# A change to a kernel

A Trainium2 kernel in raw Bass. Each change is traced through the code before it is run; then its result is given, and at the end why.

## The inputs

From the reference program:

~~~python
D_MODEL = 1024
BATCH = 1
SEQ = 512
DEPTH = 2
CHUNK = 64
Q_BLOCK = 128
N_BUCKETS = 32
MAX_DISTANCE = 128
EPS = 1e-6
A_HEADS = D_MODEL // 256
A_QK_DIM = 64
A_V_DIM = 2 * A_QK_DIM
A_WIDTH = A_HEADS * A_V_DIM
CONV_CH = D_MODEL // 2
CONV_WIDTH = 31
EVEN_IN = 3 * A_WIDTH + 2 * CONV_CH
GLA_HEADS = 4
GLA_KEY = D_MODEL // 2
GLA_VAL = D_MODEL
GLA_DK = GLA_KEY // GLA_HEADS
GLA_DV = GLA_VAL // GLA_HEADS
GATE_RANK = 16
GATE_TAU = 16.0
ODD_IN = 2 * GLA_KEY + 2 * GLA_VAL + GATE_RANK
PEER_HEADS = 8
N_KEYS = 128
N_EXPERTS = N_KEYS * N_KEYS
PEER_TOPK = 16
PEER_KEY_DIM = 256
PEER_HALF = PEER_KEY_DIM // 2
TOKEN_BLOCK = 128
kernel_name = "hybrid_diffattn_conformer_gla_peer"
_drawn_inputs = setup_inputs
def setup_inputs(seed: int = 0) -> dict:
    key = jax.random.key(seed)
    ks = iter(jax.random.split(key, 32))
    f32 = jnp.float32
    n_even = (DEPTH + 1) // 2
    n_odd = DEPTH // 2
    def nrm(shape, scale):
        return jax.random.normal(next(ks), shape, f32) * scale
    def gain(shape):
        return 1.0 + nrm(shape, 0.02)
    return {
        "x": nrm((BATCH, SEQ, D_MODEL), 1.0),
        "rel_bias": nrm((N_BUCKETS, A_HEADS), 0.1),
        "ln_mix": gain((DEPTH, D_MODEL)),
        "ln_ffn": gain((DEPTH, D_MODEL)),
        "even_w_in": nrm((n_even, D_MODEL, EVEN_IN), D_MODEL ** -0.5),
        "lam_q1": nrm((n_even, A_QK_DIM), 0.1),
        "lam_k1": nrm((n_even, A_QK_DIM), 0.1),
        "lam_q2": nrm((n_even, A_QK_DIM), 0.1),
        "lam_k2": nrm((n_even, A_QK_DIM), 0.1),
        "subln_g": gain((n_even, A_V_DIM)),
        "conv_w": nrm((n_even, CONV_WIDTH, CONV_CH), CONV_WIDTH ** -0.5),
        "conv_b": nrm((n_even, CONV_CH), 0.02),
        "conv_ln_g": gain((n_even, CONV_CH)),
        "conv_ln_b": nrm((n_even, CONV_CH), 0.02),
        "even_w_out": nrm((n_even, A_WIDTH + CONV_CH, D_MODEL), (A_WIDTH + CONV_CH) ** -0.5),
        "odd_w_in": nrm((n_odd, D_MODEL, ODD_IN), D_MODEL ** -0.5),
        "w_gate2": nrm((n_odd, GATE_RANK, GLA_KEY), GATE_RANK ** -0.5),
        "b_gate2": nrm((n_odd, GLA_KEY), 0.1),
        "gla_norm_g": gain((n_odd, GLA_DV)),
        "odd_w_out": nrm((n_odd, GLA_VAL, D_MODEL), GLA_VAL ** -0.5),
        "peer_w_query": nrm((DEPTH, D_MODEL, PEER_HEADS * PEER_KEY_DIM), D_MODEL ** -0.5),
        "peer_sub_keys": nrm((DEPTH, PEER_HEADS, 2, N_KEYS, PEER_HALF), PEER_HALF ** -0.5),
        "peer_u": nrm((DEPTH, N_EXPERTS, D_MODEL), D_MODEL ** -0.5),
        "peer_v": nrm((DEPTH, N_EXPERTS, D_MODEL), 0.25),
        "ln_final": gain((D_MODEL,)),
    }
def setup_inputs(seed=0):
    import zlib
    import numpy as np
    out = dict(_drawn_inputs(seed))
    spreads = {}
    factors = {'lam_q1': 63.302,
     'conv_ln_g': 2.825,
     'conv_ln_b': 3.035,
     'gla_norm_g': 14.551,
     'ln_final': 8.117,
     'ln_ffn': 3.034,
     'subln_g': 2.951}
    for name, (base, spread) in spreads.items():
        noise = np.random.default_rng([zlib.crc32(name.encode()), seed]).standard_normal(out[name].shape)
        drawn = base * np.exp(spread * noise) if base else spread * noise
        out[name] = __import__('jax').numpy.asarray(drawn.astype(out[name].dtype))
    for name, factor in factors.items():
        out[name] = (out[name] * factor).astype(out[name].dtype)
    return out
~~~

## The kernel

This version passes the check below. Parts that the changes do not touch are left out, as marked.

~~~python
import math
from contextlib import ExitStack
import numpy as np
import concourse.bass as bass
from concourse import mybir
F32 = mybir.dt.float32
BF16 = mybir.dt.bfloat16
U32 = mybir.dt.uint32
ALU = mybir.AluOpType
ACT = mybir.ActivationFunctionType
AX = mybir.AxisListType.X
P = 128
D = 1024
T = 512
KD = D // P
TT = T // P
# ... lines 17 to 31 left out
PH = 8
TOPK = 16
NK = 128
REL = 640
TPG = 4
NG = NK // TPG
STREAM = 2 * NK
RING = 8
CHK = 32
GT = 1
TD = T - GT * P
DT = TT - GT
NCK = TD // CHK
BT = 8
NB = TD // BT
# ... lines 47 to 55 stand in the diff
C_CONVB = C_CONVW + CT * TAPS
C_LNG = C_CONVB + CT
# ... lines 58 to 61 left out
K_ID = 0
# ... lines 63 to 70 left out
A_XS = 16384
A_PICK = 20480
A_X = A_PICK + 3 * TT * P
A_GR = A_X + 4096 + 3072 + 256
A_SMALL = A_GR + 2 * TPG * TD
A_RING = A_SMALL + 2176
ARENA = A_RING + NBUF * D
def build(nc, x_d, cols_d, const_d, hot_d, relb_d, wmix_d, wz_d, wg2_d, wq_d, u_d, ur0_d, ur1_d, v0_d, v1_d,
          gffn_d, lnf_d, out_d):
    gate_d = nc.dram_tensor("gate_scratch", [NG, P, NST, TPG * CHK], F32).ap()
    h_d = nc.dram_tensor("h_scratch", [NG, P, TPG * TD], F32).ap()
    ur_d, v_d = (ur0_d, ur1_d), (v0_d, v1_d)
    vr_d = [v.rearrange("n g (q d) -> (n g q) d", q=TPG) for v in v_d]
    skew_d = nc.dram_tensor("skew_scratch", [HEADS, P, REL], F32).ap()
    with ExitStack() as ctx:
        def sb(name, shape, dt=F32):
            return ctx.enter_context(nc.sbuf_tensor(name, shape, dt))
        def sem(name):
            return ctx.enter_context(nc.semaphore(name))
        x = sb("x_res", [P, TT, D])
        xnT = sb("xnT", [P, KD, T])
        xnh = sb("xnh", [P, KD, TD], BF16)
        xnl = sb("xnl", [P, KD, TD], BF16)
# ... lines 94 to 118 left out
        ps = ctx.enter_context(nc.psum_tensor("ps", [P, 8, 512], F32))
        def view(at, *shape):
            n = int(np.prod(shape))
            v = arena[:, at:at + n]
            if len(shape) == 1:
                return v
            names = "abcde"[:len(shape)]
            return v.rearrange(f"p ({' '.join(names)}) -> p {' '.join(names)}", **dict(zip(names[1:], shape[1:])))
# ... lines 127 to 131 left out
        ident = const[:, K_ID:K_ID + P]
# ... lines 133 to 139 left out
        xs = view(A_XS, TT, D)
        xg = xs[:, 0]
        hst = [view(A_XS + D + TPG * TD * s, TPG, TD) for s in range(2)]
        hsf = [view(A_XS + D + TPG * TD * s, TPG * TD) for s in range(2)]
        picks = view(A_PICK, 3, TT, P)
        pk = viewb(A_GR + TPG * TD, 4, TD)
        ring = [view(A_RING + D * s, D) for s in range(NBUF)]
# ... lines 147 to 183 left out
        sc2 = view(o + 2048, TT, 2, NK)
        cand = view(o + 3072, TT, CAND)
        cand2 = view(o + 3072 + TT * CAND, TT, CAND)
        gbc = view(o + 4096, D)
        eq = viewb(o + 3072, TT * TOPK, TOPK, 2)
        mul = viewb(o + 4096, TT * TOPK, TOPK, 2)
        half = viewb(o + 3072, TT * TOPK, TOPK // 2, 2)
        quarter = viewb(o + 3072 + 512, TT * TOPK, TOPK // 4, 2)
        eighth = viewb(o + 3072 + 768, TT * TOPK, TOPK // 8, 2)
        assert o + 5120 <= A_GR
        o = A_SMALL
        val = view(o, TT, 2, TOPK)
        idx = view(o + 128, TT, 2, TOPK)
        cval = view(o + 256, TT, TOPK)
        cidx = view(o + 320, TT, TOPK)
        rank = [view(o + 384 + 64 * s, TT * TOPK) for s in range(2)]
        ranks = view(o + 384, 2 * TT * TOPK)
        idx_2 = viewb(o + 512, 2, TT, TOPK, 2)
        rank_2 = viewb(o + 640, TT * TOPK, 2)
        ex = view(o + 512, TT * PH, TOPK)
        esm = view(o + 1024, TT * PH)
        erc = view(o + 1056, TT * PH)
        gt = view(o + 1088, TT, P)
        pos = [view(o + 1600 + 64 * s, TT * TOPK) for s in range(3)]
        eidx = view(o + 1792, P).bitcast(U32)
        hg = view(o + 1920, P)
        cf = view(o + 2048, P)
        assert o + 2176 <= A_RING
        gst = [xnT[:].rearrange("p k t -> p (k t)").rearrange("p (g q) -> p g q", g=NG), view(A_X, NG, TPG * CHK)]
        oh = viewb(A_X + 4096, 3, 2, BT * P)
# ... lines 214 to 224 stand in the diff
        rest_in = sem("rest_in")
        zeros_ready = sem("zeros_ready")
# ... lines 227 to 240 left out
        xs_ready = sem("xs_ready")
# ... lines 242 to 287 left out
        gelu_done = sem("gelu_done")
# ... lines 289 to 310 left out
        gat_in = [sem(f"gat_in{s}") for s in range(NBUF)]
        gat_free = sem("gat_free")
        hg_ready = sem("hg_ready")
# ... lines 314 to 330 left out
        after = [1, 0]
        @block.sync
        def _(sp):
# ... lines 334 to 356 left out
            def peer_loads(L):
                T0, G0 = STREAM * L, 2 * NG * L
                def head_load(h):
                    sp.wait_ge(s_done, h + (PH * L + 1))
# ... lines 361 to 367 left out
                for q in range(TPG):
                    sp.dma_start(raw[0][:, q], u_d[L, 0][:, q * D:(q + 1) * D]).then_inc(first_in[q], 16)
                sp.dma_start(rawf[1], u_d[L, 1]).then_inc(raw_in[1], 16)
                sp.dma_start(gbc, gffn_d[L]).then_inc(gbc_in, 16)
# ... lines 372 to 375 left out
                with sp.Fori(0, PH - 1) as h:
# ... lines 377 to 379 left out
                with sp.Fori(PH - 1, 2 * PH - 1) as h:
                    for s in range(2):
                        stream_load(u_d[L, h * 2 + (2 + s)], h * 2 + (2 + s), s)
                def gates_load(g, s):
# ... lines 384 to 389 stand in the diff
                gates_load(NG - 1, 1)
                stream_load(v_d[L][:, NG - 1], NG + 1, 1)
                for s in range(2):
                    sp.wait_ge(h_out[s], 16 * ((NG // 2 - 1) * (L + 1) + 1))
                with sp.Fori(0, NG // 2 - 1) as i:
# ... lines 395 to 404 left out
            skewed = bass.AP(skew_d.tensor, P - 1, [[REL - 1, P], [P * REL, HEADS], [1, T]])
# ... lines 406 to 413 left out
            sp.wait_ge(tile_used, STREAM + RING)
# ... lines 415 to 422 left out
            for tt in range(TT):
                sp.wait_ge(xs_ready, 4 * TT + tt + 1)
                sp.dma_start(out_d[tt * P:(tt + 1) * P], f_y[:, tt]).then_inc(y_out, 16)
            sp.wait_ge(y_out, 16 * TT)
# ... lines 427 to 447 stand in the diff
            act.sem_inc(gelu_done, 2)
            for s in range(2):
                act.dma_start(prime[s:s + 1], const_d[s:s + 1, 0:P]).then_inc(h_out[s], 16)
                act.dma_start(prime[2 + s:3 + s], const_d[s:s + 1, 0:P]).then_inc(g_out[s], 16)
            def norm_tile(k, tt):
# ... lines 453 to 456 left out
                act.activation((m_xs if k == 0 else xs)[:, tt], x[:, tt], ACT.Square, accum_out=ss[:, tt:tt + 1])
                act.drain()
                act.activation(std[:, tt:tt + 1], ss[:, tt:tt + 1], ACT.Sqrt, bias=epsc[:], scale=1.0 / D).then_inc(norm_std, 1)
# ... lines 460 to 560 left out
            def mixer1():
# ... lines 562 to 568 left out
                act.activation(g_z, ps[:, j % 2], ACT.Identity, bias=ident[:, RANK:RANK + 1]).then_inc(p_free, 1)
# ... lines 570 to 625 left out
            def arrival(L, n):
                return 16 * (16 * 2 * L + n // RING + 1 - (L + 1) * (n % RING == 0))
# ... lines 628 to 632 left out
            def peer(L):
                T0, G0 = STREAM * L, 2 * NG * L
                def ahead(n):
                    if n < TPG:
                        act.wait_ge(first_in[n], 16 * (L + 1))
                    split_hi(T0 + n, n % RING, arrival(L, n) if n >= TPG and n % TPG == 0 else None)
# ... lines 639 to 645 left out
                def tile(n, between=None):
                    c = n // TPG
# ... lines 648 to 659 stand in the diff
                    act.activation(qT.rearrange("p a b -> p (a b)"), ps[:, 2:4].rearrange("p a b -> p (a b)"),
                                   ACT.Copy).then_inc(q_out, 1)
                def scores_out(h):
                    act.wait_ge(s_done, h + (PH * L + 2))
                    act.wait_ge(topk_done, h + (PH * L + 1))
                    act.activation(sc.rearrange("p a s n -> p (a s n)"), ps[:, 4:6].rearrange("p a b -> p (a b)"),
                                   ACT.Copy).then_inc(s_out, 1)
                def gates_out(b):
                    c, at = b // 4, 2 + 2 * (b % 2)
                    act.wait_ge(g_built, NB * L + b + 3)
                    if b % 4 == 0:
                        act.wait_ge(g_out[c % 2], 16 * (NST // 2 * L + c // 2 + 1))
                    act.activation(gst[c % 2].rearrange("p g (q t) -> p (g q) t", q=TPG)[:, :, (b % 4) * BT:(b % 4 + 1) * BT],
                                   ps[:, at:at + 2].rearrange("p a (t n) -> p n (a t)", t=4),
                                   ACT.Copy).then_inc(g_read, 1)
                    if b % 4 == 3 and c < NST:
                        act.wait_ge(g_read, NB * L + b + 3)
                        act.dma_start(gate_d[:, :, c].rearrange("g p q -> p g q"), gst[c % 2]).then_inc(g_out[c % 2], 16)
                def high(k):
                    s = k % 2
                    act.wait_ge(cf_ready, NG * L + k + 1)
                    act.wait_ge(tile_used, T0 + NK + TPG * (k + 1))
                    act.activation(chi[s].rearrange("p a b -> p (a b)"), hst[s].rearrange("p a b -> p (a b)"),
                                   ACT.Copy).then_inc(chi_ready, 1)
                for n in range(NK):
                    if n < RING:
                        tile(n, {0: queries_out, 1: scores_out}.get(n))
                    else:
                        tile(n, {1: queries_out, 2: scores_out}.get(n % RING) if n < NK // 2 else None)
                    if B0 <= n < B0 + NB:
                        gates_out(n - B0)
                    if n >= TPG and n % TPG == 1 and n // TPG - 1 < NG - 2:
                        h_store(n // TPG - 1)
                    if n == NK // 2 + 4:
                        act.wait_ge(ge_sub, L + 1)
                        act.activation(ex, ex, ACT.Exp).then_inc(ge_exp, 1)
                    if n == NK // 2 + 7:
                        act.wait_ge(pick_tr, 3 * L + 1)
# ... lines 698 to 703 stand in the diff
                    if k:
                        high(k)
                    if k + 1 < NG:
                        for q in range(AHEAD - TPG if k == 0 else 0, TPG):
                            ahead(NK + TPG * (k + 1) + q)
                    if k == HG_GROUP:
                        act.wait_ge(hg_ready, L + 1)
                        act.activation(hg, hg, ACT.Gelu_apprx_tanh).then_inc(hg_act, 1)
# ... lines 712 to 718 left out
        def _(dve):
# ... lines 720 to 723 left out
            def norm_tile(k, tt):
# ... lines 725 to 727 left out
                dve.tensor_scalar((m_xs if k == 0 else xs)[:, tt], x[:, tt], rstd[:, tt:tt + 1], None, ALU.mult).then_inc(xs_ready, 1)
# ... lines 729 to 735 left out
            def norm_split(k, tt):
                norm_high(k, tt)
                if tt >= GT:
# ... lines 739 to 743 left out
                    dve.tensor_tensor(xnl[:, :, at], src, xnh[:, :, at], ALU.subtract).then_inc(xn_split, 1)
            outs = [0]
            def project_out(m):
                for step, (tt, dh) in enumerate(out_steps[m]):
# ... lines 748 to 751 left out
                    dve.tensor_tensor(xp, xp, ps[:, j % 2], ALU.add).then_inc(o_free, 1)
# ... lines 753 to 757 left out
            def mixer0():
# ... lines 759 to 765 left out
                dve.tensor_scalar(relb8[:], relb[:].unsqueeze(2).to_broadcast([32, HEADS, 32]), QK ** 0.5, None, ALU.mult).then_inc(prep, 1)
# ... lines 767 to 803 left out
                def logits(u):
# ... lines 805 to 807 left out
                    for s in range(2):
                        dve.tensor_tensor_reduce(m_e[u % 3][:, s, 0:n], ps[:, 2 + 2 * (u % 2) + s, 0:n], m_bias[:, h, T - n:T],
                                                 -(QK ** -0.5), 3e38, ALU.add, ALU.min, nmax[:, u, s:s + 1]).then_inc(l_read, 1)
                    dve.drain().then_inc(nm_ready, 1)
                def combine(u):
# ... lines 813 to 819 left out
                    dve.scalar_tensor_tensor(e1, e2, ratio[:, u:u + 1], e1, ALU.mult, ALU.add).then_inc(p_ready, 1)
                def values_out(u):
                    dve.wait_ge(ao_done, u + 1)
                    dve.tensor_scalar(m_ao[:, u // HEADS, (u % HEADS) * DV:(u % HEADS + 1) * DV], ps[:, 7, 0:DV],
                                      einv[:, u, 0:1], None, ALU.mult).then_inc(ao_out, 1)
                def scale_heads(tt):
                    for h in range(HEADS):
                        u = HEADS * tt + h
                        a = m_ao[:, tt, h * DV:(h + 1) * DV]
                        dve.tensor_scalar(a, a, hrstd[:, u:u + 1], None, ALU.mult).then_inc(heads_ready, 1)
# ... lines 830 to 834 left out
                dve.tensor_tensor(m_sig[:, 0], m_sig[:, 0], m_sig[:, 1], ALU.add).then_inc(conv_done, 1)
                for u in range(16):
                    combine(u)
                    if u == 0:
                        dve.wait_ge(st_done, 1)
                        for ct in range(CT):
                            dve.scalar_tensor_tensor(m_y[:, ct], ps[:, 7], -1.0 / (CT * P), m_y[:, ct],
                                                     ALU.mult, ALU.add).then_inc(yc_ready, 1)
# ... lines 843 to 846 left out
                    if u == 1:
# ... lines 848 to 851 left out
                        dve.tensor_tensor(m_sig[:, 2], m_sig[:, 2], m_sig[:, 3], ALU.add).then_inc(sq_sum, 1)
# ... lines 853 to 858 left out
                    if u == 5:
                        for ct in range(CT):
                            dve.tensor_tensor(m_y[:, ct], m_y[:, ct], m_rs, ALU.mult).then_inc(cn_ready, 1)
# ... lines 862 to 874 left out
            def mixer1():
                dve.wait_ge(lg_abs, 1)
                dve.tensor_tensor(g_nla, g_rl, g_ab, ALU.add).then_inc(nla_ready, 1)
                for tt in range(TT):
                    dve.wait_ge(p_free, U0 + 1 + TT + HEADS + TT + 1 + tt + 1)
                    dve.tensor_tensor(g_k[:, tt], g_k[:, tt], g_dec[:, tt], ALU.mult).then_inc(kdec_ready, 1)
                def states(n):
                    hp, i = n // TT, n % TT
                    dve.wait_ge(kv_done, n + 1)
                    for c in (2 * i, 2 * i + 1):
                        for h in (2 * hp, 2 * hp + 1):
# ... lines 886 to 888 left out
                            else:
                                dve.wait_ge(st_ready, 4 * n + h % 2 + (1 if c % 2 else -1))
                                dve.scalar_tensor_tensor(g_st[:, c, h], g_st[:, c - 1, h], dcy[:, h, c:c + 1], kv,
                                                         ALU.mult, ALU.add).then_inc(st_ready, 1)
                def gated_heads(tt):
                    dve.wait_ge(go_ss, HEADS * (tt + 1))
                    dve.wait_ge(p_free, U0 + 1 + TT + HEADS + TT + 1 + TT + 2 * TT + TT + tt + 1)
                    for b in range(2):
                        g = g_g[:, tt, b * 512:(b + 1) * 512]
                        dve.tensor_tensor(g, g, ps[:, 4 + 2 * (tt % 2) + b], ALU.mult).then_inc(go_out, 1)
                def scale_heads(tt):
# ... lines 900 to 904 left out
                    for h in range(HEADS):
                        g = g_g[:, tt, h * DVG:(h + 1) * DVG]
                        dve.tensor_scalar(g, g, hrstd[:, tt * HEADS + h:tt * HEADS + h + 1], None,
                                          ALU.mult).then_inc(heads_ready, 1)
# ... lines 909 to 929 left out
            def arrival(L, n):
                return 16 * (16 * 2 * L + n // RING + 1 - (L + 1) * (n % RING == 0))
            def split_lo(n, s, first):
# ... lines 933 to 935 left out
                dve.tensor_tensor(lo[:, s], raw[s // TPG][:, s % TPG], hi[:, s], ALU.subtract).then_inc(lo_ready, 1)
            def peer(L):
                T0, G0 = STREAM * L, 2 * NG * L
                def ahead(n):
                    if n < TPG:
                        dve.wait_ge(first_in[n], 16 * (L + 1))
                    split_lo(T0 + n, n % RING, arrival(L, n) if n >= TPG and n % TPG == 0 else None)
                norm_split(2 * L + 1, TT - 1)
                for n in range(AHEAD):
                    ahead(n)
# ... lines 946 to 969 stand in the diff
                    pairs = [(tt, s) for tt in range(TT) for s in range(2)]
# ... lines 971 to 977 stand in the diff
                        dve.max(val[:, tt, s, 0:8], sc[:, tt, s])
                    dve.drain()
                    for tt, s in pairs:
                        dve.max_index(idx[:, tt, s, 0:8].bitcast(U32), val[:, tt, s, 0:8], sc[:, tt, s])
                        dve.match_replace(sc2[:, tt, s], val[:, tt, s, 0:8], sc[:, tt, s], -3e38)
                    dots(1 if h else 0)
                    dve.drain()
                    for tt, s in pairs:
                        dve.max(val[:, tt, s, 8:16], sc2[:, tt, s])
                    dve.drain()
# ... lines 988 to 994 stand in the diff
                    dve.memset(cand[:, :, 64:80], -3e38)
                    for first, rows, width in ((0, 4, TOPK), (4, TOPK - 4, 4)):
# ... lines 997 to 999 left out
                        dve.tensor_tensor(cand[:, :, at:at + rows * width].rearrange("p t (a b) -> p t a b", a=rows),
                                          a, b, ALU.add)
                    dve.drain()
# ... lines 1003 to 1009 stand in the diff
                        dve.match_replace(cand2[:, tt], cval[:, tt, 0:8], cand[:, tt], -3e38)
                    dve.drain()
# ... lines 1012 to 1018 stand in the diff
                    dve.tensor_copy(picks[:, 2, :, h * TOPK:(h + 1) * TOPK], cval)
                    dve.drain()
                    ci = cidx.rearrange("p a k -> p (a k)").bitcast(U32)
                    side, shift, low = [p.bitcast(U32) for p in pos]
                    dve.tensor_scalar(side, ci, 6, None, ALU.logical_shift_right)
                    dve.drain()
                    dve.tensor_scalar(shift, side, -2.0, 4.0, ALU.mult, ALU.add)
                    dve.tensor_scalar(low, side, -12.0, 15.0, ALU.mult, ALU.add)
                    dve.drain()
# ... lines 1028 to 1034 stand in the diff
                    dve.tensor_copy(rank_2.rearrange("p a c -> p (a c)"), ranks.bitcast(U32))
                    dve.drain()
                    dve.tensor_tensor(eq, iota_2[:, 0:TOPK].unsqueeze(1).to_broadcast([P, TT * TOPK, TOPK, 2]),
                                      rank_2.unsqueeze(2).to_broadcast([P, TT * TOPK, TOPK, 2]), ALU.is_equal)
                    dve.drain()
                    dve.tensor_tensor(mul.rearrange("p (x k) r c -> p x k (r c)", x=2 * TT),
                                      eq.rearrange("p (x k) r c -> p x k (r c)", x=2 * TT),
                                      idx_2.rearrange("p s t r c -> p (s t) (r c)").unsqueeze(2)
                                      .to_broadcast([P, 2 * TT, TOPK // 2, 2 * TOPK]), ALU.mult)
                    ahead(RING * h + 13)
                    dve.drain()
                    for src, dst, n in ((mul, half, 8), (half, quarter, 4), (quarter, eighth, 2)):
                        dve.tensor_tensor(dst.rearrange("p a r c -> p a (r c)"), src[:, :, 0:n].rearrange("p a r c -> p a (r c)"),
                                          src[:, :, n:2 * n].rearrange("p a r c -> p a (r c)"), ALU.add)
                        dve.drain()
                    found = view(A_PICK, 2 * TT, P)[:, :, h * TOPK:(h + 1) * TOPK].rearrange("p x (k c) -> p x k c", c=2)
                    ends = eighth.rearrange("p (x k) r c -> p x k r c", x=2 * TT)
                    last = dve.tensor_tensor(found, ends[:, :, :, 0], ends[:, :, :, 1], ALU.add)
                    last.then_inc(topk_done, 1)
                    dve.drain()
# ... lines 1055 to 1060 stand in the diff
                top = pv[:, :, 0:1].to_broadcast([P, TT * PH, TOPK])
                dve.tensor_tensor(ex, pv, top, ALU.subtract).then_inc(ge_sub, 1)
                for n in range(6, 11):
                    ahead(NK // 2 + n)
                    if n < 9:
                        dots(2)
                dve.wait_ge(ge_exp, L + 1)
                dve.tensor_reduce(esm, ex, AX, ALU.add)
                dve.drain()
                dve.reciprocal(erc, esm)
                dve.drain()
                dve.tensor_tensor(gt.rearrange("p a (h k) -> p (a h) k", h=PH), ex,
# ... lines 1073 to 1078 stand in the diff
                dve.tensor_tensor(pk[:, 3], ps[:, 7, 0:TD], pk[:, 2], ALU.subtract)
                dve.wait_ge(pick_i, L + 1)
                dve.drain()
                def along(k, b):
                    v = pk[:, k, b * BT:(b + 1) * BT].rearrange("p (a c) -> p a c", c=2)
                    return v.unsqueeze(2).to_broadcast([P, BT // 2, P, 2])
                def hots(b):
                    hot = [oh[:, k, b % 2].rearrange("p (a n c) -> p a n c", n=P, c=2) for k in range(3)]
                    every = iota_2[:].unsqueeze(1).to_broadcast([P, BT // 2, P, 2])
                    dve.wait_ge(g_built, NB * L + b + 1)
# ... lines 1089 to 1091 left out
                    dve.tensor_tensor(hot[2], hot[1], along(3, b), ALU.mult)
                    dve.tensor_tensor(hot[1], hot[1], along(2, b), ALU.mult).then_inc(oh_ready, 1)
                def scale(k):
                    s, g = k % 2, (k + NG - 2) % NG
                    if k < 2:
                        dve.wait_ge(gelu_done, NK * L + TPG * (g + 1) + 2)
                    dve.wait_ge(gh_in[s], (32 * (NG // 2) - 16) * L + 16 + 32 * (k // 2))
                    h4 = hst[s].rearrange("p q (c t) -> p q c t", t=CHK)
                    early = h4[:, :, 0:NST]
                    dve.tensor_tensor(early, early, gr[s].rearrange("p c q t -> p q c t"), ALU.mult)
                    dve.wait_ge(g_read, NB * (L + 1) + 2)
                    for c in range(2):
                        late = h4[:, :, NST + c]
                        dve.tensor_tensor(late, late, gst[c][:, g].rearrange("p (q t) -> p q t", q=TPG), ALU.mult)
                    dve.drain().then_inc(cf_ready, 1)
# ... lines 1107 to 1113 stand in the diff
                    if n == NK - 4:
                        scale(0)
                    if n == NK - 2:
                        low(0)
                    if B0 <= n < B0 + NB:
# ... lines 1119 to 1124 stand in the diff
                dots(1)
                low(1)
                for k in range(NG):
                    if k > 1:
                        scale(k)
                        if k > HG_GROUP:
                            sums(1)
                        else:
                            dots(1)
                        low(k)
                    if 0 < k < NG - 1:
                        for q in range(TPG):
                            ahead(NK + TPG * (k + 1) + q)
                    if k < HG_GROUP:
# ... lines 1139 to 1150 stand in the diff
                for tt in range(GT, TT):
                    dve.wait_ge(out_done, DT * L + tt)
                    xp = x[:, tt].rearrange("p (a b) -> p a b", a=2)
                    dve.tensor_tensor(xp, xp, ps[:, 2 * tt:2 * tt + 2], ALU.add).then_inc(x_new, 1)
# ... lines 1155 to 1164 left out
            def closing(tt):
# ... lines 1166 to 1170 left out
                dve.scalar_tensor_tensor(f_y[:, tt], x[:, tt], rstd[:, tt:tt + 1], f_g, ALU.mult,
                                         ALU.mult).then_inc(xs_ready, 1)
# ... lines 1173 to 1177 left out
        def _(pe):
            pe.sem_inc(tile_used, RING)
# ... lines 1180 to 1183 left out
            def turned(k, tt):
# ... lines 1185 to 1190 left out
                pe.wait_ge(xs_ready, TT * k + tt + 1)
# ... lines 1192 to 1248 left out
            def mixer0():
# ... lines 1250 to 1280 left out
                for bank, c in zip(banks, (0, 2)):
                    first_half(bank, c, slice(T // 2, T)).then_inc(p_done, 1)
# ... lines 1283 to 1490 left out
            def peer(L):
# ... lines 1492 to 1497 left out
                halves = slice(0, T // 2), slice(T // 2, T)
                pe.wait_ge(wq_in, 16 * (PH * L + 1))
# ... lines 1500 to 1508 left out
                def tile(first, j):
                    n = first + (T0 + j)
                    pe.wait_ge(hi_ready, n + 1)
                    pe.wait_ge(lo_ready, n + 1)
                    pe.wait_ge(gelu_done, first + (NK * L + j + 1))
                    j %= RING
# ... lines 1515 to 1523 stand in the diff
                    for tt in range(TT):
                        for s in range(2):
# ... lines 1526 to 1531 left out
                for j in range(1, RING):
                    tile(0, j)
                for h in range(1, PH):
                    tile(h * RING, 0)
                    pe.wait_ge(wq_in, h * 16 + 16 * (PH * L + 1))
                    for s in range(2):
                        last = queries(s, slice(0, T))
                    last.then_inc(q_done, 1)
                    tile(h * RING, 1)
                    scores(h)
                    for j in range(2, RING):
                        tile(h * RING, j)
                for j in range(B0 - NK // 2):
                    tile(0, NK // 2 + j)
                    if j == RING - 1:
                        pe.wait_ge(topk_done, PH * (L + 1) + 1)
                        for k in range(2):
                            for tt in range(GT, TT):
                                last = pe.transpose(ps[:, 6 - k, (tt - GT) * P:(tt - GT + 1) * P], picks[:, k, tt], ident)
                            last.then_inc(pick_tr, 1)
                    if j == RING:
                        pe.wait_ge(ge_ready, L + 1)
                        for tt in range(GT, TT):
                            last = pe.transpose(ps[:, 7, (tt - GT) * P:(tt - GT + 1) * P], gt[:, tt], ident)
                        last.then_inc(pick_tr, 1)
                def batch(first, b):
                    n = first + (NB * L + b)
                    pe.wait_ge(oh_ready, n + 1)
                    pe.wait_ge(g_read, n + 1)
                    hot = [oh[:, k, b % 2].rearrange("p (a n c) -> p a n c", n=P, c=2) for k in range(3)]
                    for t in range(BT):
                        g = ps[:, 2 + 2 * (b % 2) + t // 4, (t % 4) * P:(t % 4 + 1) * P]
                        first, high, low = [k[:, t // 2, :, t % 2] for k in hot]
# ... lines 1565 to 1574 stand in the diff
                def products(s, q, tt, stop, start=False):
                    ch = chi[s][:, q, tt * P:(tt + 1) * P]
# ... lines 1577 to 1582 left out
                def group(i, s, opens=False):
                    pe.wait_ge(clo_ready, i * 2 + (NG * L + s + 3))
                    for q in range(TPG):
                        n = i * RING + (T0 + NK + TPG * s + q)
# ... lines 1587 to 1675 left out
~~~

## The check

Each version is built for the chip and then run in the instruction-level simulator with its race detector on. The run must end, and the outputs must be finite and agree with the reference within bounds. A version can fail by a data race, a semaphore race, a deadlock, NaN or inf, wrong values, a read of memory that it has not written, or a refusal by the build. The simulator fills memory that was never written with NaN and refuses most reads of bytes that still belong to an earlier tile.

## Change 1, to the kernel above

~~~diff
--- before.py
+++ after.py
@@ -47,9 +47,21 @@
 NBUF = 5
 NST = NCK - 2
 B0 = NK // 2 + 12
-HG_GROUP = 4
+HG_GROUP = 7
 CAND = 128
 AHEAD = 6
+EX = 32
+TU = TD - EX
+EXJ = P // EX
+EXK = TOPK // EXJ
+E_LO = P - EX
+U_JOBS = []
+for _h in range(4):
+    U_JOBS += [("main", _h * TOPK + _k) for _k in range(TOPK)] + [("extra", _h * EXK + _k) for _k in range(EXK)]
+U_JOBS += [("extra", 4 * EXK + _k) for _k in range((PH - 4) * EXK)]
+U_JOBS += [("main", 4 * TOPK + _k) for _k in range((PH - 4) * TOPK)]
+NU = len(U_JOBS)
+JOBS = NU + P
 C_GAIN = 0
 C_SUBG = C_GAIN + 4 * KD
 C_CONVW = C_SUBG + 1
@@ -214,11 +226,27 @@
         gr_at = [A_GR, A_GR + TPG * TD]
         gr = [view(at, NST, TPG, CHK) for at in gr_at]
         grf = [view(at, NST, TPG * CHK) for at in gr_at]
+        xg_ex = view(A_GR, D)
+        spare = [A_GR + NST * TPG * CHK, A_GR + TPG * TD + NST * TPG * CHK]
+        e_move = view(spare[0], EXJ - 1, PH * EXK).bitcast(U32)
+        eidx_ex = view(spare[0] + (EXJ - 1) * PH * EXK, PH * EXK).bitcast(U32)
+        hg_ex = view(spare[0] + EXJ * PH * EXK, PH * EXK)
+        act_ex = view(spare[1], EXJ, PH * EXK)
+        assert EXJ * PH * EXK + PH * EXK <= TPG * (TD - NST * CHK)
         c_at = [A_X + 4096, A_X + 4096 + TPG * TD]
         chi = [viewb(at, TPG, TD) for at in c_at]
         clo = [viewb(at + TPG * TD // 2, TPG, TD) for at in c_at]
         f_g = view(0, D)
         f_y = view(4096, TT, D)
+        xg_ex_in = sem("xg_ex_in")
+        e_ready_ex = sem("e_ready_ex")
+        shift_in = sem("shift_in")
+        hg_ex_ready = sem("hg_ex_ready")
+        hg_ex_act = sem("hg_ex_act")
+        act_ex_in = sem("act_ex_in")
+        coef_ex = sem("coef_ex")
+        coef_ex_tr = sem("coef_ex_tr")
+        h_ones = sem("h_ones")
         ident_in = sem("ident_in")
         cols_in = sem("cols_in")
         relb_in = sem("relb_in")
@@ -384,6 +412,7 @@
                     sp.dma_start(grf[s], gate_d[g]).then_inc(gh_in[s], 16)
                 for s in range(2):
                     sp.wait_ge(g_out[s], 16 * (NST // 2 * (L + 1) + 1))
+                sp.wait_ge(hg_ex_ready, L + 1)
                 gates_load(NG - 2, 0)
                 stream_load(v_d[L][:, NG - 2], NG, 0)
                 sp.wait_ge(g_read, NB * (L + 1) + 2)
@@ -427,21 +456,40 @@
         @block.gpsimd
         def _(pool):
             pool.memset(m_up[:, :, 0:TAPS - 1], 0.0).then_inc(pool_prep, 1)
-            def gather(L, g):
-                n = 2 * P * L + g
+            def gather(L, i):
+                n = JOBS * L + i
+                kind, g = U_JOBS[i] if i < NU else ("sum", i - NU)
                 if n >= NBUF:
                     pool.wait_ge(gat_free, n - NBUF + 1)
-                if g < P and g % TOPK == 0:
+                if kind == "main" and g % TOPK == 0:
                     pool.wait_ge(eidx_ready, PH * L + g // TOPK + 1)
-                at = bass.IndirectOffsetOnAxis(ap=eidx[:, g % P:g % P + 1], axis=0)
-                pool.indirect_dma_start(ring[n % NBUF], None, ur_d[L] if g < P else vr_d[L], at).then_inc(gat_in[n % NBUF], 16)
-            for g in range(2 * P):
-                gather(0, g)
+                if kind == "extra" and g % EXK == 0:
+                    pool.wait_ge(shift_in, 16 * (EXJ - 1) * (PH * L + g // EXK + 1))
+                col = eidx_ex[:, g:g + 1] if kind == "extra" else eidx[:, g:g + 1]
+                at = bass.IndirectOffsetOnAxis(ap=col, axis=0)
+                pool.indirect_dma_start(ring[n % NBUF], None, vr_d[L] if kind == "sum" else ur_d[L], at).then_inc(gat_in[n % NBUF], 16)
+            def shift(L, h):
+                pool.wait_ge(e_ready_ex, 2 * (PH * L + h + 1))
+                at = slice(h * EXK, (h + 1) * EXK)
+                for j in range(EXJ - 1):
+                    pool.dma_start(eidx_ex[j * EX:(j + 1) * EX, at], e_move[E_LO:P, j, at]).then_inc(shift_in, 16)
+            def rows_for_extras(L):
+                pool.wait_ge(xs_ready, TT * (2 * L + 2))
+                for j in range(EXJ):
+                    pool.dma_start(xg_ex[j * EX:(j + 1) * EX], xs[E_LO:P, TT - 1]).then_inc(xg_ex_in, 16)
+            def gathers(L):
+                rows_for_extras(L)
+                shifts = {U_JOBS.index(("main", h * TOPK)): h for h in range(4)}
+                shifts.update({U_JOBS.index(("extra", (h - 1) * EXK)): h for h in range(4, PH)})
+                for i in range(JOBS):
+                    if i in shifts:
+                        shift(L, shifts[i])
+                    gather(L, i)
+            gathers(0)
             pool.wait_ge(tile_used, STREAM + RING)
-            pool.wait_ge(gat_free, 2 * P)
+            pool.wait_ge(gat_free, JOBS)
             pool.memset(g_z, 0.0).then_inc(pool_prep, 1)
-            for g in range(2 * P):
-                gather(1, g)
+            gathers(1)
         @block.scalar
         def _(act):
             act.sem_inc(g_read, 2)
@@ -648,12 +696,15 @@
                     ahead(n + AHEAD)
                     if n % TPG == 0:
                         act.wait_ge(h_out[c % 2], 16 * ((NG // 2 - 1) * L + c // 2 + 1))
+                    if n == TPG:
+                        act.wait_ge(xg_ex_in, 16 * EXJ * (L + 1))
                     if between:
                         between(n // RING)
                     act.wait_ge(tile_used, T0 + n + 1 + RING)
-                    act.activation(hst[c % 2][:, n % TPG], ps[:, n % 2, 0:TD], ACT.Gelu_apprx_tanh).then_inc(gelu_done, 1)
+                    act.activation(hst[c % 2][:, n % TPG, 0:TU], ps[:, n % 2, 0:TU], ACT.Gelu_apprx_tanh).then_inc(gelu_done, 1)
                 def h_store(c):
                     act.wait_ge(gelu_done, NK * L + TPG * (c + 1) + 2)
+                    act.wait_ge(h_ones, 2 * (L + 1))
                     act.dma_start(h_d[c], hsf[c % 2]).then_inc(h_out[c % 2], 16)
                 def queries_out(h):
                     act.wait_ge(q_done, h + (PH * L + 1))
@@ -698,6 +749,13 @@
                         act.activation(pk[:, 0], ps[:, 6, 0:TD], ACT.Copy)
                         act.wait_ge(pick_tr, 3 * L + 2)
                         act.activation(pk[:, 1], ps[:, 5, 0:TD], ACT.Copy).then_inc(pick_i, 1)
+                    if n == B0 + 16:
+                        act.wait_ge(hg_ex_ready, L + 1)
+                        act.activation(hg_ex, hg_ex, ACT.Gelu_apprx_tanh).then_inc(hg_ex_act, 1)
+                    if n == B0 + 17:
+                        act.wait_ge(hg_ex_act, L + 1)
+                        for j in range(EXJ):
+                            act.dma_start(act_ex[E_LO:P, j], hg_ex[j * EX:(j + 1) * EX]).then_inc(act_ex_in, 16)
                     if n == NK - 3:
                         high(0)
                 for k in range(NG):
@@ -946,24 +1004,34 @@
                 dve.wait_ge(gbc_in, 16 * (L + 1))
                 dve.tensor_tensor(xg, xg, gbc, ALU.mult)
                 dve.drain()
+                dve.wait_ge(xg_ex_in, 16 * EXJ * (L + 1))
+                dve.tensor_tensor(xg_ex, xg_ex, gbc, ALU.mult)
+                for q in range(2):
+                    dve.memset(hst[q][:, :, TU:TD], 1.0).then_inc(h_ones, 1)
+                dve.drain()
                 taken = [0]
+                left = {"main": P, "extra": PH * EXK}
                 def taken_in():
-                    n = 2 * P * L + taken[0]
+                    n = JOBS * L + taken[0]
                     taken[0] += 1
                     dve.wait_ge(gat_in[n % NBUF], 16 * (n // NBUF + 1))
-                    return ring[n % NBUF], (n % P)
+                    return ring[n % NBUF]
                 def dots(count):
                     for _ in range(count):
-                        if taken[0] < P:
-                            row, g = taken_in()
-                            dve.tensor_tensor_reduce(row, row, xg, 1.0, 0.0, ALU.mult, ALU.add,
-                                                     hg[:, g:g + 1]).then_inc(gat_free, 1)
-                            if taken[0] == P:
-                                dve.drain().then_inc(hg_ready, 1)
+                        if taken[0] < NU:
+                            kind, g = U_JOBS[taken[0]]
+                            row = taken_in()
+                            by, to = (xg, hg) if kind == "main" else (xg_ex, hg_ex)
+                            dve.tensor_tensor_reduce(row, row, by, 1.0, 0.0, ALU.mult, ALU.add,
+                                                     to[:, g:g + 1]).then_inc(gat_free, 1)
+                            left[kind] -= 1
+                            if left[kind] == 0:
+                                dve.drain().then_inc(hg_ready if kind == "main" else hg_ex_ready, 1)
                 def sums(count):
                     for _ in range(count):
-                        if taken[0] < 2 * P:
-                            row, g = taken_in()
+                        if taken[0] < JOBS:
+                            g = taken[0] - NU
+                            row = taken_in()
                             dve.scalar_tensor_tensor(x[:, 0], row, cf[:, g:g + 1], x[:, 0], ALU.mult, ALU.add).then_inc(gat_free, 1)
                             dve.drain()
                 for h in range(PH):
@@ -971,7 +1039,7 @@
                     ahead(RING * h + 6)
                     ahead(RING * h + 7)
                     late = 0 < h < PH - 1
-                    dots(3 if h else 0)
+                    dots(4 if late else 3 if h else 0)
                     dve.wait_ge(s_out, h + (PH * L + 1))
                     ahead(RING * h + 8)
                     for tt, s in pairs:
@@ -988,7 +1056,7 @@
                     ahead(RING * h + 9)
                     for tt, s in pairs:
                         dve.max_index(idx[:, tt, s, 8:16].bitcast(U32), val[:, tt, s, 8:16], sc2[:, tt, s])
-                    dots(2 if late else 0)
+                    dots(2 if late else 1 if h else 0)
                     dve.drain()
                     for s in range(2):
                         dve.tensor_copy(idx_2[:, s], idx[:, :, s].bitcast(U32).unsqueeze(3).to_broadcast([P, TT, TOPK, 2]))
@@ -1003,7 +1071,7 @@
                     for tt in range(TT):
                         dve.max(cval[:, tt, 0:8], cand[:, tt])
                     ahead(RING * h + 10)
-                    dots(1 if late else 0)
+                    dots(1 if h else 0)
                     dve.drain()
                     for tt in range(TT):
                         dve.max_index(cidx[:, tt, 0:8].bitcast(U32), cval[:, tt, 0:8], cand[:, tt])
@@ -1012,7 +1080,7 @@
                     for tt in range(TT):
                         dve.max(cval[:, tt, 8:16], cand2[:, tt])
                     ahead(RING * h + 11)
-                    dots(1 if late else 0)
+                    dots(1 if h else 0)
                     dve.drain()
                     for tt in range(TT):
                         dve.max_index(cidx[:, tt, 8:16].bitcast(U32), cval[:, tt, 8:16], cand2[:, tt])
@@ -1028,7 +1096,7 @@
                     dve.tensor_tensor(side, ci, shift, ALU.logical_shift_right)
                     dve.tensor_tensor(rank[1].bitcast(U32), ci, low, ALU.bitwise_and)
                     ahead(RING * h + 12)
-                    dots(1 if late else 0)
+                    dots(1 if h else 0)
                     dve.drain()
                     dve.tensor_scalar(rank[0].bitcast(U32), side, TOPK - 1, None, ALU.bitwise_and)
                     dve.drain()
@@ -1055,6 +1123,13 @@
                     at = slice(h * TOPK, (h + 1) * TOPK)
                     dve.scalar_tensor_tensor(eidx[:, at], picks[:, 0, 0, at], float(NK), picks[:, 1, 0, at],
                                              ALU.mult, ALU.add).then_inc(eidx_ready, 1)
+                    mine = [picks[E_LO:P, s, TT - 1, at] for s in range(2)]
+                    near = slice(h * EXK, (h + 1) * EXK)
+                    moved = [p[:, 0:(EXJ - 1) * EXK].rearrange("p (j k) -> p j k", j=EXJ - 1) for p in mine]
+                    dve.scalar_tensor_tensor(e_move[E_LO:P, :, near], moved[0], float(NK), moved[1],
+                                             ALU.mult, ALU.add).then_inc(e_ready_ex, 1)
+                    dve.scalar_tensor_tensor(eidx_ex[E_LO:P, near], mine[0][:, (EXJ - 1) * EXK:], float(NK), mine[1][:, (EXJ - 1) * EXK:],
+                                             ALU.mult, ALU.add).then_inc(e_ready_ex, 1)
                     dots(3 if late else 0)
                 dve.drain()
                 pv = picks[:, 2].rearrange("p a (h k) -> p (a h) k", h=PH)
@@ -1073,6 +1148,7 @@
                                   erc.unsqueeze(2).to_broadcast([P, TT * PH, TOPK]), ALU.mult).then_inc(ge_ready, 1)
                 for n in range(11, 13):
                     ahead(NK // 2 + n)
+                    dots(3)
                 dve.wait_ge(pick_tr, 3 * L + 3)
                 dve.tensor_copy(pk[:, 2], ps[:, 7, 0:TD])
                 dve.drain()
@@ -1107,7 +1183,22 @@
                 def low(k):
                     dve.wait_ge(chi_ready, NG * L + k + 1)
                     dve.tensor_tensor(clo[k % 2], hst[k % 2], chi[k % 2], ALU.subtract).then_inc(clo_ready, 1)
+                def extra_gates():
+                    dve.wait_ge(act_ex_in, 16 * EXJ * (L + 1))
+                    g4 = gt[E_LO:P, TT - 1].rearrange("p (h j k) -> p h j k", h=PH, j=EXJ)
+                    a4 = act_ex[E_LO:P].rearrange("p j (h k) -> p h j k", h=PH)
+                    dve.tensor_tensor(g4, g4, a4, ALU.mult).then_inc(coef_ex, 1)
+                def extra_turned():
+                    dve.wait_ge(coef_ex_tr, L + 1)
+                    dve.tensor_copy(pk[:, 2, TU:TD], ps[:, 6, 0:EX])
+                    dve.drain()
+                    dve.tensor_tensor(pk[:, 3, TU:TD], ps[:, 6, 0:EX], pk[:, 2, TU:TD], ALU.subtract)
+                    dve.drain()
                 for n in range(NK // 2 + 7, NK):
+                    if n == B0 + 28:
+                        extra_gates()
+                    if n == B0 + NB - EX // BT:
+                        extra_turned()
                     if B0 <= n < B0 + NB:
                         hots(n - B0)
                     ahead(n + AHEAD)
@@ -1119,6 +1210,8 @@
                         dots(n % 2)
                     elif B0 <= n < NK - 2:
                         dots(2)
+                    elif n < B0:
+                        dots(1)
                 for q in range(AHEAD - TPG, TPG):
                     ahead(NK + TPG + q)
                 scale(1)
@@ -1139,12 +1232,12 @@
                         dots(4 if k else 3)
                     else:
                         if k == HG_GROUP:
-                            assert taken[0] == P
+                            assert taken[0] == NU
                             dve.wait_ge(hg_act, L + 1)
                             dve.tensor_tensor(cf, hg, gt[:, 0], ALU.mult)
                             dve.drain()
-                        sums(4)
-                assert taken[0] == 2 * P
+                        sums(5 if k % 2 else 4)
+                assert taken[0] == JOBS
                 dve.drain().then_inc(x_new, 1)
                 if L == 0:
                     norm_tile(2, 0)
@@ -1515,9 +1608,9 @@
                     for kd in range(KD):
                         uh = hi[:, j, kd * P:(kd + 1) * P]
                         ul = lo[:, j, kd * P:(kd + 1) * P]
-                        pe.matmul(ps[:, j % 2, 0:TD], uh, xnh[:, kd], start=kd == 0, stop=False)
-                        pe.matmul(ps[:, j % 2, 0:TD], uh, xnl[:, kd], start=False, stop=False)
-                        last = pe.matmul(ps[:, j % 2, 0:TD], ul, xnh[:, kd], start=False, stop=kd == KD - 1)
+                        pe.matmul(ps[:, j % 2, 0:TU], uh, xnh[:, kd, 0:TU], start=kd == 0, stop=False)
+                        pe.matmul(ps[:, j % 2, 0:TU], uh, xnl[:, kd, 0:TU], start=False, stop=False)
+                        last = pe.matmul(ps[:, j % 2, 0:TU], ul, xnh[:, kd, 0:TU], start=False, stop=kd == KD - 1)
                     last.then_inc(tile_used, 1)
                 def scores(h):
                     pe.wait_ge(q_out, h + (PH * L + 1))
@@ -1565,10 +1658,15 @@
                         pe.matmul(g, first, high, start=True, stop=False)
                         last = pe.matmul(g, first, low, start=False, stop=True)
                     last.then_inc(g_built, 1)
-                with pe.Fori(0, NB // RING) as i:
+                with pe.Fori(0, NB // RING - 1) as i:
                     for j in range(RING):
                         tile(i * RING, B0 + j)
                         batch(i * RING, j)
+                pe.wait_ge(coef_ex, L + 1)
+                pe.transpose(ps[:, 6, 0:EX], gt[E_LO:P, TT - 1], ident[E_LO:P, E_LO:P]).then_inc(coef_ex_tr, 1)
+                for j in range(RING):
+                    tile(NB - RING, B0 + j)
+                    batch(NB - RING, j)
                 for j in range(B0 + NB, NK):
                     tile(0, j)
                 pe.wait_ge(g_read, NB * (L + 1) + 2)
~~~

### Trace

1. The diff, hunk by hunk.
- Constants: HG_GROUP 7; EX=32, EXJ=4, EXK=4, TU=352, E_LO=96; `U_JOBS`, NU, JOBS.
- Buffers in A_GR: `xg_ex`, `e_move`, `eidx_ex`, `hg_ex`, `act_ex`; nine semaphores.
- SP: waits `hg_ex_ready` before `gates_load(NG - 2, 0)`.
- Pool: new gather order, `shift`, `rows_for_extras`.
- ACT: gelu on 0:TU, waits on `xg_ex_in` and `h_ones`, gelu of `hg_ex`, four DMAs to `act_ex`.
- DVE: scales `xg_ex`, memsets hst tails to 1.0, new dots/sums counts, extra indices, `extra_gates`, `extra_turned`.
- PE: tiles of width TU; a transpose of `gt` into bank 6; the last 8 batches peeled.

2. Space. TD=384, TPG*TD=1536, NST=10, so gr[0] uses 1280 words and 256 are spare. `xg_ex` takes A_GR+0..1024, inside gr[0]. The first spare holds 96+32+32=160 words. pk covers A_GR+1536..2304 and `act_ex` starts at +2816. No overlap among live data: gr[0] is loaded only after `hg_ex_ready`, the last read of `xg_ex`.

3. Does `xg_ex` read xs tile 3 before hst[1] overwrites it? hst[1] covers words 2560..4096 of xs, tile 3 is 3072..4096. ACT waits `xg_ex_in` at n=4, its first write to hst[1]; hst[0] ends at 2560. DVE waits `xg_ex_in` 64*(L+1) before the memset. The pool waits `xs_ready` 8 and 16, which are all tiles of norm 1 and norm 3. PE's transposes of xs precede DVE's `norm_split(2*L+1, TT-1)`. Closed.

4. Ones in the tails: memsets go to columns 352..383, gelu writes 0..351, so they are disjoint. `h_store` waits `h_ones` 2*(L+1); groups NG-2 and NG-1 keep their ones in hst, and the others reload them from h_d. Multiplied by gates that carry gate*activation, this gives the coefficient. All of bank columns 352.. is no longer read.

5. Jobs. Indices 0..79 are main 16 + extra 4 for heads 0..3, 80..95 extras of heads 4..7, 96..159 mains of heads 4..7; NU=160, JOBS=288. DVE dots: head 0 none, heads 1..6 take 4+1+2+1+1+1+3=13, head 7 takes 8. Taken after heads 1..7: 13, 26, 39, 52, 65, 78, 86. Job 22 (head 2) is main of head 1, ready. Job 76 (end of head 6) needs shift(4), ready. Job 84 needs shift(6), ready. No deadlock there. Then 6 gives 92 and 3+3 gives 98, so `hg_ex_ready` (job 95) fires before the `pick_tr` wait. n=71..75 gives 103, odd n of 76..123 gives 127, n=124,125 gives 131, then 132; k=0..6 adds 3, 4, 5, 5, 5, 5 and caps at 160 at k=6. The assert at k=7 holds. Sums offered: 13*5+12*4+24=137, capped at 128. Good.

6. Indices. `e_move[E_LO:P, :, near]` is [32,3,4] from columns 0..11 of the head, and `eidx_ex[E_LO:P, near]` from 12..15. All operands start at partition 96. `g4` as (h j k) matches `a4` from p j (h k). Mapping is right.

7. PE transpose: `gt[E_LO:P, TT-1]` is [32,128] with a [32,32] identity at partition 96, a legal row tile; the output is [128,32] in bank 6. Earlier use of bank 6, ACT's copy to pk[:,0], is before `pick_i`, on which DVE waits before n=104. DVE reads the bank in `extra_turned` at n=120, before scale(0) at n=124. `hots(44)` at n=120 is the first to read columns 352.., after the drain. PE waits `coef_ex` after batch 39 (tile 115); DVE gives it at n=104, after ACT's n=93. No cycle. In-place change of gt follows the `pick_tr` 3L+3 wait. The lines that open the output banks are left out, but low(0) and high(0) both follow n=120.

8. Ring slots: n runs on over layers, `gat_free` is one per job, and `gat_in[n % NBUF]` has one DMA outstanding per slot. Clean. `xg_ex_in` and `act_ex_in` each take four DMAs and are waited for at the full total with no later DMA issued. Clean.

9. `shift_in`: three DMAs of 16 per head, all on one semaphore. The wait is `pool.wait_ge(shift_in, 16 * (EXJ - 1) * (PH * L + g // EXK + 1))` at each head's first extra gather. Early heads: shift(0) at job 0, wait 48 at job 16, shift(1) at job 20. Shift(1) is issued after shift(0) was waited for, so 48 can come only from shift(0). Shift(1) to shift(3) go the same way: shift(3) at job 60.

10. Is that still so from head 4 on? The dictionary puts h=4 at `("extra", (h - 1) * EXK)` = extra 12 = job 76. The loop calls `shift(L, shifts[i])` before `gather(L, i)`. So at job 76 shift(4) starts its three DMAs, and only then comes the wait for shift(3), 16*3*4=192. The counter stands at 144 plus whatever has come of shift(3) and shift(4): 96 increments may arrive, and 48 satisfy the wait. Between job 60 and job 76 the pool waits only for `eidx_ready` and `gat_free`, neither of which follows from shift(3)'s arrival.

11. Does the queue order the DMAs? The Trainium skill's DMA page says that DMAs through one engine or queue are not ordered in completion, and that two DMAs in flight sharing a semaphore can let a wait pass before the first has fully landed. Shift(4) can therefore supply increments for shift(3)'s wait. The same repeats at job 80 (shift(5) before wait 240), job 84 (shift(6) before 288) and job 88 (shift(7) before 336); only the last wait, 384 at job 92, is unambiguous. In layer 1 the same pattern returns from 384 on.

12. Forecast. Arithmetic, space, job counts and bank 6 all close. The `shift_in` wait of 192 at job 76 can be met by different increments, whatever the schedule; the gather's read of `eidx_ex` then has no firm order after shift(3)'s write. The likely report is a semaphore race; values would mostly be right in practice because shift(3) is issued 16 gathers earlier.

Verdict before the run: it fails with a semaphore race (chance of passing: 22 in 100).

### Result

The version failed with a semaphore race.

~~~text
SemaphoreRace: Pool (I-811) waits for semaphore $102 shift_in >= 240, which can be met by Pool (I-784) (incremented it to 208), Pool (I-785) (incremented it to 224), Pool (I-786) (incremented it to 240) and also by Pool (I-805) (incremented it to 256), Pool (I-806) (incremented it to 272), Pool (I-807) (incremented it to 288): on hardware the wait may pass after either.
~~~

## Trying a fix

Steps 10 and 11 found it. I-784 to I-786 are `shift(0, 4)`, I-805 to I-807 `shift(0, 5)`; both feed the wait for 240 at job 80. A repair must order each shift's increments after its predecessor's, at all eight heads and between layers.

~~~diff
--- before.py
+++ after.py
@@ -470,4 +470,5 @@
                 pool.indirect_dma_start(ring[n % NBUF], None, vr_d[L] if kind == "sum" else ur_d[L], at).then_inc(gat_in[n % NBUF], 16)
             def shift(L, h):
+                pool.wait_ge(shift_in, 16 * (EXJ - 1) * (PH * L + h))
                 pool.wait_ge(e_ready_ex, 2 * (PH * L + h + 1))
                 at = slice(h * EXK, (h + 1) * EXK)
~~~

Before `shift(L, h)` issues, only 48 * (PH * L + h) increments exist, and the new wait takes all of them. The later wait at a gather may see newer increments, but those are ordered after the counted ones, so it is safe. The added wait depends only on DMAs already issued, so no cycle arises. Risk remains in what the first report hid: likely the reuse of A_GR after the mixers, bank 6, or the values of the extra path. Chance of passing: 77 in 100.

The patched version passed the check.

The pass confirms that the added wait closes the reported race; the patched version was not run on a chip. It cures the fault. "must order each shift's increments after its predecessor's, at all eight heads" is too wide: only shifts 5 to 7 lacked order. Their overlap with the shift before is given up. Calling `gather` before `shift` in `gathers` would also serve, untested. The A_GR risk guessed at left-out lines.

## Why change 1 failed

The Trainium skill's DMA page decides it: two DMAs in flight on one semaphore can fill each other's count. Before the change there was no `shift_in`; the gathers read `eidx` after `eidx_ready`, and `gat_in` had a semaphore per ring slot. A chip could be harmed too, since one engine's early increments can stand in for another's missing data, and the gather reads stale or unwritten `eidx_ex`.

The trace in hindsight. Steps 9 to 11 decided it, and step 11 lists the reported wait at job 80. Steps 10 and 12 chose 192 at job 76 first: "neither of which follows from shift(3)'s arrival" is false. By job 75 `gat_free` >= 71 shows job 70 complete, a gather issued after shift 3; the skill's DMA page has all 16 engines post an increment for a DMA from the Pool queue, each landing after that engine's earlier writes, so shift 3 has landed. The message accordingly does not name the wait that step 12 forecasts. Step 12 is false there too: the wait of 192 cannot be met by increments of shift 4 in place of shift 3's, and the gather's read is ordered after shift 3's write. The sentence of step 11 that "Shift(4) can therefore supply increments for shift(3)'s wait" rests on the same false step; its waits at jobs 80, 84 and 88 stand. When shift 5 is issued at job 80, only jobs up to 74 are proved complete, all issued before shift 4. The pass of the patched version supports the closed steps on space, counts and bank 6 for the simulator only.

To carry over. When DMA batches share one counting semaphore and a loop issues the next batch just before waiting for the previous one, check for each wait whether something that the issuer has already waited for proves that the earlier batch landed before the next is issued; the distance between issues can differ from head to head.
